# A change to a kernel

A Trainium2 kernel in raw Bass. Each change is traced through the code before it is run; then its result is given, and at the end why.

## The inputs

From the reference program:

~~~python
D_MODEL = 1024
BATCH = 1
SEQ = 256
DEPTH = 2
DEC_BATCH = 8
DEC_SEQ = 8
PAST_LEN = 1024
PAGE_SIZE = 128
N_MIXERS = 2
N_GDN_LAYERS = (DEPTH + 1) // 2
N_NSA_LAYERS = DEPTH // 2
RMS_EPS = 1e-6
GDN_QK_HEADS = 8
GDN_V_HEADS = 16
GDN_DK = 128
GDN_DV = 128
GDN_QK_DIM = GDN_QK_HEADS * GDN_DK
GDN_V_DIM = GDN_V_HEADS * GDN_DV
GDN_CONV_CH = 2 * GDN_QK_DIM + GDN_V_DIM
GDN_CONV_W = 4
GDN_CHUNK = 64
GDN_PROJ = GDN_CONV_CH + GDN_V_DIM + 2 * GDN_V_HEADS
NSA_HEADS = 16
NSA_KV_GROUPS = 4
NSA_GROUP_SIZE = NSA_HEADS // NSA_KV_GROUPS
NSA_DH = 64
NSA_Q_DIM = NSA_HEADS * NSA_DH
NSA_KV_DIM = NSA_KV_GROUPS * NSA_DH
NSA_N_KV = 6
NSA_N_GATES = 3
NSA_PROJ = NSA_Q_DIM + NSA_N_KV * NSA_KV_DIM + NSA_N_GATES * NSA_HEADS
CMP_STRIDE = 16
CMP_LEN = 2 * CMP_STRIDE
CMP_HIDDEN = 256
SEL_BLOCK = 64
SEL_TOPN = 8
WINDOW = 512
NSA_Q_BLOCK = 64
NEG_INF = -1e30
FORCE_SCORE = 1e9
D_FF = 2816
FFN_CONV_W = 3
kernel_name = "hybrid_gdn_nsa_convffn_step"
~~~

The reference program's inputs, by name, type and shape:

~~~text
x_prompt: float32 [1, 256, 1024]
x_sample: float32 [8, 8, 1024]
cache_nsa_kv: float32 [1, 80, 128, 4, 4, 64]
cache_nsa_win: float32 [1, 8, 512, 2, 4, 64]
state_gdn_s: float32 [1, 8, 16, 128, 128]
state_gdn_conv: float32 [1, 8, 3, 4096]
state_ffn_conv: float32 [2, 8, 2, 2816]
page_table: int32 [8, 8]
gdn_norm: float32 [1, 1024]
gdn_w_in: float32 [1, 1024, 6176]
gdn_conv_w: float32 [1, 4, 4096]
gdn_a_log: float32 [1, 16]
gdn_dt_bias: float32 [1, 16]
gdn_out_norm: float32 [1, 128]
gdn_w_out: float32 [1, 2048, 1024]
nsa_norm: float32 [1, 1024]
nsa_w_in: float32 [1, 1024, 2608]
nsa_cmp_pe: float32 [1, 2, 32, 64]
nsa_cmp_w1: float32 [1, 2, 32, 64, 256]
nsa_cmp_w2: float32 [1, 2, 256, 64]
nsa_w_out: float32 [1, 1024, 1024]
ffn_norm: float32 [2, 1024]
ffn_w_up: float32 [2, 1024, 5632]
ffn_conv_w: float32 [2, 3, 2816]
ffn_w_down: float32 [2, 2816, 1024]
final_norm: float32 [1024]
~~~

## The kernel

This version passes the check below. Parts that the changes do not touch are left out, as marked.

~~~python
from contextlib import ExitStack
import numpy as np
import concourse.bass as bass
from concourse import mybir
ALU = mybir.AluOpType
ACT = mybir.ActivationFunctionType
F32 = mybir.dt.float32
F32R = mybir.dt.float32r
I32 = mybir.dt.int32
AX = mybir.AxisListType
P = 128
D = 1024
KD = D // P
TP, NB, TQ = 256, 8, 8
TS = NB * TQ
T = TP + TS
EPS = 1e-6
QKH, VH, DK = 8, 16, 128
# ... lines 19 to 24 left out
NFT = FF // P
FW = 3
FP = FW - 1
HEADS, GROUPS, DH = 16, 4, 64
# ... lines 29 to 45 left out
RING = 4
SLOT = NFT * P
UNITS = {}
# ... lines 49 to 51 left out
    UNITS[_name] = (_at, _n)
    _at += _n
SPLITS = {}
# ... lines 55 to 57 left out
    SPLITS[_name] = (_at, _n)
# ... lines 59 to 62 left out
    parts, where, at = [], {}, 0
# ... lines 64 to 135 left out
        self.sem, self.order, self.at, self.first = sem, order, 0, len(order) if lag else 1 if loop else 0
        self.index = {name: n for n, name in enumerate(order)}
        assert len(self.index) == len(order)
    def step(self, name):
        assert self.order[self.at] == name, (name, self.order[self.at])
        self.at = (self.at + 1) % len(self.order)
        return 1
    def count(self, name, it=0):
        return it * len(self.order) + self.index[name] + 1 + self.first
# ... lines 145 to 148 left out
        self.low, self.high, self.cut, self.size, self.at = low, high, cut, size, 0
    def take(self, *dims, parts=P, off=None):
        n = int(np.prod(dims))
        if off is None:
            off = self.at
            self.at += n
        assert off + n <= self.size and (off >= self.cut or off + n <= self.cut), (off, n)
        ap = self.high[0:parts, off - self.cut:off - self.cut + n] if off >= self.cut else self.low[0:parts, off:off + n]
        return shaped(ap, dims)
# ... lines 158 to 164 left out
def build(nc, ins, outs, where, base_cols):
    ctx = ExitStack()
    with ctx:
        def sem(name):
            return ctx.enter_context(nc.semaphore(name))
        def steps(name, order, loop=False, lag=False):
            return Steps(sem(name), order, loop, lag)
        size, cut = 53072, 22840
# ... lines 173 to 176 left out
        psum = ctx.enter_context(nc.psum_tensor("psum", [P, 8, 512], F32))
        space = Space(sbuf_low, sbuf_high, cut, size)
# ... lines 179 to 188 left out
        ident, ones = const("ident"), const("ones")
# ... lines 190 to 217 left out
        ring_lo = [rounded(f"weights_low{j}", ring[j]) for j in range(RING)]
        hi_at = size - RING * KD * 256
        hi_ring = [rounded(f"weights_high{j}", space.take(KD * 256, off=hi_at + j * KD * 256)) for j in range(RING)]
# ... lines 221 to 227 left out
        hi_done, lo_done = sem("weights_high_part_done"), sem("weights_low_part_done")
        x_hi, x_lo = sem("activations_high_part_done"), sem("activations_low_part_done")
# ... lines 230 to 232 left out
        unit_done = sem("unit_done")
        lane_free = [sem(f"lane{l}_banks_free") for l in range(2)]
# ... lines 235 to 241 left out
        space.at = phase
# ... lines 243 to 255 left out
        for half in range(2):
# ... lines 257 to 287 left out
            pe.matmul(psum[:, SUM_BANK, 0:T], ones, rinv, start=True, stop=True).then_inc(pe_steps.sem, pe_steps.step("sum"))
# ... lines 289 to 370 left out
                self.pe_steps = steps(f"{name}_summed", ["sum"])
# ... lines 372 to 398 left out
                pe.matmul(psum[:, SUM_BANK, 0:T], ones, rinv, start=True, stop=True).then_inc(self.pe_steps.sem, self.pe_steps.step("sum"))
            def act_root(self, act):
                act.wait_ge(self.pe_steps.sem, self.pe_steps.count("sum"))
# ... lines 402 to 437 left out
        def stream(sp, name, source, only=None):
# ... lines 439 to 472 left out
        def low_part(eng, name, u, kn):
            w = UNITS[name][0] + u
            hi = (hi_wide if "down" in name else hi_ring)[w % RING]
# ... lines 476 to 478 left out
        def free_count(name, i, j, l):
            return lane_before[l][name] + 4 * i + j + 1
# ... lines 481 to 486 left out
        def bank(name, j, l):
            return psum[:, 2 * l + (UNITS[name][0] + j) % 2, :]
        def one(ap):
            return ap.rearrange("p o t -> p (o t)")
        def three_products(pe, out, w_hi, w_lo, x_hi_tile, x_lo_tile, first, last):
            pe.matmul(out, w_lo, x_hi_tile, start=first, stop=False)
            pe.matmul(out, w_hi, x_lo_tile, start=False, stop=False)
            return pe.matmul(out, w_hi, x_hi_tile, start=False, stop=last)
        def multiply_unit(pe, name, i, j, tile, high, low, kn, lanes=(0, 1), from_tile=None):
            w = UNITS[name][0] + j
            pe.wait_ge(lo_done, w + 4 * i + 1)
            lo, hi = ring_lo[w % RING], (hi_wide if "down" in name else hi_ring)[w % RING]
            for l in lanes:
                pe.wait_ge(lane_free[l], free_count(name, i, j, l))
                for k in range(kn):
                    if from_tile is not None and k >= from_tile and l == lanes[0]:
                        pe.wait_ge(x_lo, SPLITS[name][0] + k + 1)
                    last = three_products(pe, bank(name, j, l)[:, 0:T], tile(hi, k, l), tile(lo, k, l), high(k), low(k),
                                          k == 0, k == kn - 1)
                last.then_inc(half_done if l == 0 else unit_done, 1)
# ... lines 507 to 521 left out
        def single_tile(kn):
            return lambda sl, k, l: sl[:, 0:kn * P].rearrange("p (k n) -> p k n", k=kn)[:, k, :]
# ... lines 524 to 548 left out
        space.at = phase
        qkv = space.take(NCT, T)
        z = space.take(VH, T)
        core = space.at
# ... lines 553 to 653 left out
        def pool_gdn_in(pool):
# ... lines 655 to 657 left out
            for j in range(NCT):
# ... lines 659 to 662 left out
                pool.wait_ge(lane_free[l], read_count("gdn_in", 0, u, l))
# ... lines 664 to 677 left out
        space.at = core
# ... lines 679 to 726 left out
        def act_squares(act, a):
            if a >= 2:
                act.wait_ge(S4["pe"].sem, S4["pe"].count(f"sum{a - 2}"))
# ... lines 730 to 752 left out
        def dve_gates(dve):
# ... lines 754 to 777 left out
            dve.reciprocal(inv_qk, inv_qk).then_inc(dve_steps.sem, dve_steps.step("inv"))
# ... lines 779 to 792 left out
            def normed(a):
                dve.wait_ge(S4["pe"].sem, S4["pe"].count(f"wide{a}"))
# ... lines 795 to 816 left out
        def pe_square_sums(pe, a):
# ... lines 818 to 823 left out
            last.then_inc(S4["pe"].sem, S4["pe"].step(f"sum{a}"))
        def pe_spread(pe, a):
            if a == 0:
                pe.wait_ge(S4["dve"].sem, S4["dve"].count("inv"))
# ... lines 828 to 830 left out
            for c in range(4):
                r = slice(32 * c, 32 * c + 32)
                last = pe.matmul(psum[:, 4 + c, 0:T], ident[r, 32 * c + a:32 * c + a + 1].to_broadcast([32, P]), inv_qk[r, :], start=True, stop=True)
            last.then_inc(S4["pe"].sem, S4["pe"].step(f"wide{a}"))
        def pe_turn_gates(pe):
            pe.wait_ge(S4["dve"].sem, S4["dve"].count(f"out{VH - 1}"))
            for u, (c0, n) in enumerate(((0, P), (P, P), (TP, TS))):
                for c in range(4):
                    at = (u * 4 + c) * VH
                    pe.transpose(psum[0:n, 4, at:at + VH], rows4[:, c, c0:c0 + n], ident[0:VH, 0:VH])
            at = (2 * 4 + C_N) * VH
            pe.matmul(psum[TS:P, 4, at:at + VH], gx[1][:, TP:T], ident[0:VH, 0:VH], start=True, stop=True).then_inc(S4["pe"].sem, S4["pe"].step("turned"))
        space.at = scratch
        W3 = 3 * P
        kS = space.take(W3)
# ... lines 846 to 854 stand in the diff
            hd.append(h)
        ktok = space.take(3, P)
        kqmask = kmask_space[:, 0:NB * 2 * 32].rearrange("p (e b x c) -> p e b x c", e=2, b=4, x=2)
        for h in hd:
            h["P"] = h["bts"]
            h["Y"] = space.take(W3)
            h["dec"] = h["Y"][:, 0:T]
        ones_rounded = rounded("ones_rounded", const("spare")[:, 1300:1300 + P])
        row_src = [hd[h]["rows"][64 * h:64 * h + LOW_AT + VH] for h in range(2)]
        row_ones = [ones_rounded[64 * h:64 * h + LOW_AT + VH, :] for h in range(2)]
        o_heads = qkv[:, 2 * QKH:, :]
# ... lines 866 to 872 stand in the diff
        S5 = dict(
            pe=steps("core_pe", ["gram0", "gram"] + both(["rows"]) + ["ktok"]
                     + [f"{x}{k}" for k in range(1, SMALL) for x in ("cp", "cx")]
                     + [f"{x}{k}{h}" for k in range(SMALL, LEVELS) for x in "pxy" for h in range(2) if not (x == "x" and k == LEVELS - 1)]
                     + both(["vtok", "ks", "v0", "s1", "ks1", "v1", "s2", "o"]) + both(["snew"]), lag=True),
            dve=steps("core_dve", both(["bts", "d", "cd", "at1"]) + ["atc", "ya", "yb", "x0"] + both(["at2"])
                      + ["cp1"] + both(["qkd"]) + ["cx1", "cy1"] + both(["qd"]) + [f"{x}{k}" for k in range(2, SMALL) for x in ("cp", "cx", "cy")]
                      + both(["X", "Y"]) + [f"{x}{k}{h}" for k in range(SMALL, LEVELS) for x in "pxy" for h in range(2) if not (x == "x" and k == LEVELS - 1)]
                      + both(["rs", "vn0", "vns", "s1", "r1", "vn1", "s2", "row"]) + both(["snew"]), lag=True),
            act=steps("core_act", both(["egc", "dec"]) + ["ktok"] + both(["v", "kdec", "r"]) + both(["qs"]) + both(["o"]) + ["k", "q"], lag=True),
            pool=steps("core_pool", ["lo1", "kmask"] + [f"lo{m}" for m in range(2, 7)] + ["s0g0", "s0g1", "lo7", "spread0", "spread1", "lo0next"], lag=True))
        NC2 = 2 * NCMP
        UNITS_CMP = NB
        at = idle_at
        slot_at = [ring_at + j * SLOT for j in range(RING)]
# ... lines 888 to 890 left out
        assert SLOT - KD * 256 >= 3 * CHID and ring_at - columns_at >= 2 * CHID + 4 * DH
# ... lines 892 to 898 left out
        def piece(start, apart):
# ... lines 900 to 907 left out
        at = slot_at[3]
# ... lines 909 to 944 left out
        def load_out(sp, u):
            w = UNITS["gdn_out"][0] + u
            for dst, src in out_source(u, slot(w)):
                sp.dma_start(dst, src).then_inc(w_in[w % RING], 16)
        def sp_compress(sp):
# ... lines 950 to 957 left out
            def store_pair(g, v):
                i = g + 4 * v
                for h in range(2):
                    sp.wait_ge(S5["dve"].sem, S5["dve"].count(f"snew{h}", i))
                    sp.dma_start(new[bass.ds(2 * i + h, 1)].rearrange("o k b v -> (o k) b v"), hd[h]["S0"]).then_inc(state_out, 16)
                    sp.dma_start(first[bass.ds(2 * i + h, 1)].rearrange("o k v -> (o k) v"), hd[h]["S"][:, 1, :]).then_inc(state_out, 16)
# ... lines 964 to 979 left out
            sp.wait_ge(unit_done, W1_LOW[0][2])
            load_w1(0, 0)
            sp.wait_ge(unit_done, RAW_FRESH[0])
            load_raw(pages, 0, 0)
            for m in range(1, 5):
                sp.wait_ge(unit_done, W1_LOW[m][2])
                load_w1(0, m)
            sp.wait_ge(unit_done, RAW_FRESH[1])
# ... lines 988 to 991 left out
            for v in range(2):
# ... lines 993 to 1002 left out
                else:
                    for u, free in enumerate(("t3", "u2", "u4")):
# ... lines 1005 to 1010 left out
        def turn_rows(pe, u, m, first=False):
# ... lines 1012 to 1018 left out
            else:
                pe.wait_ge(C["act"].sem, c_count("act", f"c{m - 1}", u))
            for j in range(4):
                c0 = (j % 2) * P
                last = pe.transpose(psum[:, T_BANK, j * P:(j + 1) * P], raw[m // 4][:, 2 * (m % 4) + j // 2, c0:c0 + P], ident)
# ... lines 1024 to 1037 stand in the diff
                rows = (turned_low if part == "low_rows" else turned_high)[m % TURNED][:, 8 * half:8 * half + 4 * NC2]
                last = pe.matmul(psum[:, H_BANK[t], 0:4 * NC2], weights[:, t * P:(t + 1) * P], rows,
                                 start=(m == 0 and half == 0 and part == "low_weights"), stop=(m == 7 and half == 1 and part == "low_rows"))
                if part == "low_rows" and half == 1:
                    if t == 1:
                        done = C["pe"].step(f"u{m}")
                        if none_follows:
                            done += C["pe"].step(none_follows)
                        last.then_inc(C["pe"].sem, done)
                    elif m == 7:
                        last.then_inc(C["pe"].sem, C["pe"].step("h0"))
        def group_at(g):
            return (4 * (g % 2) + 2 * (g // 2)) * NCMP
        def compressed_rows(pe, u, v, last_unit=False):
# ... lines 1052 to 1068 left out
            last.then_inc(C["pe"].sem, 1 if last_unit else C["pe"].step("o_prev"))
        def copy_turned_rows(act, u, m, first=False, none_follow=()):
# ... lines 1071 to 1080 left out
            act.copy(turned_high[m % TURNED], turned[m % TURNED]).then_inc(C["act"].sem, step("r") + sum(C["act"].step(x) for x in none_follow))
# ... lines 1082 to 1090 left out
            else:
                for b in range(2):
                    ins_ = act.copy(cv_stage[:, b, :], psum[64 * b:64 * b + NCMP, T_BANK, 0:KV_DIM])
            ins_.then_inc(C["act"].sem, 1 if last_unit else C["act"].step("s_prev"))
        sq6 = qkv[:, 0:2 * QKH, :]
# ... lines 1096 to 1103 stand in the diff
            act.activation(sq6[:, 4 * a:4 * a + 4, :], o_heads[:, 4 * a:4 * a + 4, :], ACT.Square).then_inc(S6["act"].sem, S6["act"].step(f"sq{a}"))
        def pe_o_sums(pe, a):
            pe.wait_ge(S6["act"].sem, S6["act"].count(f"sq{a}"))
            if a == 0:
                pe.wait_ge(S5["dve"].sem, S5["dve"].count("qkd1", QKH - 1))
            for c in range(4):
                last = pe.matmul(psum[32 * c:32 * c + 32, 0, 0:T], pick_wide[:, 3 - a:35 - a], sq6[:, 4 * a + c, :], start=(a == 0), stop=(a == 3))
            last.then_inc(S6["pe"].sem, S6["pe"].step(f"sum{a}"))
        def dve_gated(dve, g):
            dve.wait_ge(S5["act"].sem, S5["act"].count("o1", 2 * g + 1))
            gate, o = z[:, 4 * g:4 * g + 4, :], o_heads[:, 4 * g:4 * g + 4, :]
            dve.scalar_tensor_tensor(out=gate, in0=o, scalar=out_norm, in1=gate, op0=ALU.mult, op1=ALU.mult).then_inc(
                S6["dve"].sem, S6["dve"].step(f"gated{g}"))
        state_in, state_out, pads = sem("states_in"), sem("states_out"), sem("core_pads")
        GQ_BANK, A_BANK, B_BANK = 0, (1, 3), (2, 4)
        G_COLS, Q_COLS = slice(P * 3, P * 3 + TS), slice(P * 3 + TS, P * 4)
        STATES = 64
# ... lines 1121 to 1129 left out
                pe_core_pair(pe, i, 1)
            pe_core_pair(pe, 7, 1, "last")
            compressed_rows(pe, 7, 1, last_unit=True)
        def pe_core_pair(pe, i, v, place=None):
            first = place == "first"
# ... lines 1135 to 1143 stand in the diff
                for c0, n in chunk[:2]:
                    last = pe.matmul(psum[:, GQ_BANK, b * TP + c0:b * TP + c0 + n], kS[:, c0:c0 + P], rhs[:, c0:c0 + n], start=True, stop=True)
            last.then_inc(pe_steps.sem, pe_steps.step("gram0"))
            turn_rows(pe, i, 1)
            fill(0, 1)
# ... lines 1149 to 1152 left out
            for q, banks in ((0, A_BANK), (1, B_BANK)):
# ... lines 1154 to 1157 left out
            fill(1, 4)
# ... lines 1159 to 1161 left out
                compressed_rows(pe, i - 1, before)
            pe.wait_ge(dve_steps.sem, dve_steps.count("bts1", i))
            for u in range(3):
                last = pe.transpose(psum[:, B_BANK[1], u * P:(u + 1) * P], kS[:, u * P:(u + 1) * P], ident)
            last.then_inc(pe_steps.sem, pe_steps.step("ktok"))
# ... lines 1167 to 1188 stand in the diff
                    d = hd[h]
                    pe.wait_ge(dve_steps.sem, dve_steps.count(f"Y{h}" if k == SMALL else f"x{k - 1}{h}", i))
                    for c0, n in chunk[:2]:
                        last = pe.matmul(psum[:, A_BANK[h], c0:c0 + n], d["at"][:, c0:c0 + P], d["X"][:, c0:c0 + n], start=True, stop=True)
                    last.then_inc(pe_steps.sem, pe_steps.step(f"p{k}{h}"))
                fill(22 if k == SMALL else 23, 23 if k == SMALL else 24)
# ... lines 1195 to 1201 left out
                for h in range(2):
# ... lines 1203 to 1206 left out
                    for c0, n in chunk[:2]:
                        last = pe.matmul(psum[:, B_BANK[h], c0:c0 + n], d["P"][:, c0:c0 + P], d["Y"][:, c0:c0 + n], start=True, stop=True)
# ... lines 1209 to 1240 left out
            for h in range(2):
# ... lines 1242 to 1244 left out
                pe.matmul(psum[:, B_BANK[h], 0:P], d["kdec"][:, 0, :], d["vn"][:, 0, :], start=True, stop=True).then_inc(pe_steps.sem, pe_steps.step(f"s1{h}"))
            turn_rows(pe, i, 7)
            for h in range(2):
                d = hd[h]
                pe.wait_ge(dve_steps.sem, dve_steps.count(f"s1{h}", i))
                pe.matmul(psum[:, B_BANK[h], P:2 * P], kS[:, P:2 * P], d["S"][:, 0, :], start=True, stop=True).then_inc(pe_steps.sem, pe_steps.step(f"ks1{h}"))
            fill(27, 28)
            for h in range(2):
                d = hd[h]
                pe.wait_ge(dve_steps.sem, dve_steps.count(f"r1{h}", i))
                pe.matmul(psum[:, B_BANK[h], 2 * P:3 * P], d["Y"][:, P:2 * P], d["R"][:, 1, :], start=True, stop=True).then_inc(pe_steps.sem, pe_steps.step(f"v1{h}"))
# ... lines 1256 to 1258 left out
            for h in range(2):
                d = hd[h]
                pe.wait_ge(dve_steps.sem, dve_steps.count(f"vn1{h}", i))
                pe.matmul(psum[:, B_BANK[h], 3 * P:4 * P], d["kdec"][:, 1, :], d["vn"][:, 1, :], start=True, stop=True).then_inc(pe_steps.sem, pe_steps.step(f"s2{h}"))
# ... lines 1263 to 1272 left out
            for h in range(2):
                d = hd[h]
                pe.wait_ge(pool_steps.sem, pool_steps.count(f"spread{h}", i))
# ... lines 1276 to 1281 left out
        def act_core(act):
            act.sem_inc(S5["act"].sem, S5["act"].first - 2)
            act.sem_inc(C["act"].sem, C["act"].first - 2)
            act.sem_inc(state_out, 16)
# ... lines 1286 to 1298 left out
        def take(act, i, x):
            if x == "k":
                return act.copy(kS[:, 0:T], one(qkv[:, bass.ds(QKH + i, 1), :]))
            return act.copy(qS, one(qkv[:, bass.ds(i, 1), :]))
        def act_core_pair(act, g, i, v, place=None):
            act_steps, dve_steps, pe_steps = S5["act"], S5["dve"], S5["pe"]
            copy_turned_rows(act, i, 1, none_follow=("s_prev",) if place == "first" else ())
            for h in range(2):
                act.wait_ge(pe_steps.sem, pe_steps.count(f"rows{h}", i))
                act.wait_ge(S5["pool"].sem, S5["pool"].all_before(i))
                act.activation(hd[h]["egc"], psum[:, A_BANK[h], 0:T], ACT.Exp).then_inc(act_steps.sem, act_steps.step(f"egc{h}"))
# ... lines 1310 to 1317 left out
            act.copy(ktok, psum[:, B_BANK[1], 0:W3].rearrange("p (u c) -> p u c", u=3)).then_inc(act_steps.sem, act_steps.step("ktok"))
# ... lines 1319 to 1321 left out
            for h in range(2):
                act.copy(hd[h]["v"][:, 0:T], one(qkv[:, bass.ds(2 * QKH + 2 * i + h, 1), :])).then_inc(act_steps.sem, act_steps.step(f"v{h}"))
            copy_turned_rows(act, i, 3)
            act.wait_ge(act_steps.sem, act_steps.count("ktok", i))
            for h in range(2):
                for u in range(3):
                    last = act.activation(hd[h]["kdec"][:, u, :], ktok[:, u, :], ACT.Copy, scale=gtok[:, u, C_E, bass.ds(2 * i + h, 1)])
                last.then_inc(act_steps.sem, act_steps.step(f"kdec{h}"))
# ... lines 1330 to 1352 left out
            if place == "last":
# ... lines 1354 to 1356 left out
                act.wait_ge(S6["pe"].sem, S6["pe"].count("sum3"))
                act.wait_ge(S5["dve"].sem, S5["dve"].count("Y1", i))
                act.activation(root_o, psum[:, 0, 0:T], ACT.Sqrt, bias=eps_col, scale=1.0 / DK).then_inc(S6["act"].sem, S6["act"].step("root"))
# ... lines 1360 to 1367 left out
        def dve_core(dve):
            dve_steps, pe_steps, act_steps, pool_steps = S5["dve"], S5["pe"], S5["act"], S5["pool"]
            dve.sem_inc(dve_steps.sem, dve_steps.first - 4)
            dve.memset(kS[:, T:W3], 0.0).then_inc(pads, 1)
            for h in range(2):
                rows_of(dve, 0, h).then_inc(dve_steps.sem, 2)
            for h in hd:
                for name in ("v", "at", "bts", "Y"):
                    dve.memset(h[name][:, T:W3], 0.0).then_inc(pads, 1)
            dve.wait_ge(pads, 9)
            for h in hd:
                dve.tensor_copy(h["qkd"][TS:P, TP:T], ident[TS:P, TS:P]).then_inc(pads, 1)
# ... lines 1380 to 1384 left out
            dve.reciprocal(inv_o, root_o).then_inc(S6["dve"].sem, S6["dve"].step("inv"))
        def dve_core_pair(dve, i, col, is_last=False):
                dve_steps, pe_steps, act_steps, pool_steps = S5["dve"], S5["pe"], S5["act"], S5["pool"]
                for h in range(2):
                    dve.wait_ge(pe_steps.sem, pe_steps.count(f"rows{h}", i))
                    dve.tensor_tensor(hd[h]["bts"][:, 0:T], psum[:, B_BANK[h], 0:T], const("strict3"), ALU.mult).then_inc(dve_steps.sem, dve_steps.step(f"bts{h}"))
                for h in range(2):
                    dve.wait_ge(act_steps.sem, act_steps.count(f"egc{h}", i))
# ... lines 1393 to 1403 left out
                    dve.tensor_tensor(hd[h]["at"][:, 0:TP], psum[:, GQ_BANK, 0:TP], hd[h]["dec"][:, 0:TP], ALU.mult)
                    dve.tensor_tensor(hd[h]["at"][:, TP:T], psum[:, A_BANK[0], G_COLS], hd[h]["dec"][:, TP:T], ALU.mult).then_inc(dve_steps.sem, dve_steps.step(f"at1{h}"))
# ... lines 1406 to 1418 left out
                dve.transpose(compact[1], compact[2]).then_inc(dve_steps.sem, dve_steps.step("x0"))
                for h in range(2):
                    dve.tensor_tensor(hd[h]["at"][:, 0:T], hd[h]["at"][:, 0:T], hd[h]["bts"][:, 0:T], ALU.mult).then_inc(dve_steps.sem, dve_steps.step(f"at2{h}"))
                for k in range(1, SMALL):
                    nc_ = 3 if k < 3 else 2
                    out_of = lambda b: psum[:, b, 0:192].rearrange("p (h c j) -> p h c j", h=2, c=3)[:, :, 0:nc_, :]
                    dve.wait_ge(pe_steps.sem, pe_steps.count(f"cp{k}", i))
                    if k < 3:
                        dve.tensor_tensor(six(compact[3]), six(psum[:, B_BANK[0], 0:192]), const(f"block_level{k}").unsqueeze(1).to_broadcast([P, 6, 32]),
                                          ALU.mult).then_inc(dve_steps.sem, dve_steps.step(f"cp{k}"))
                    else:
                        for h in range(2):
                            last = dve.tensor_tensor(P_c[:, h, 0:2, :], out_of(B_BANK[0])[:, h], const(f"block_level{k}").unsqueeze(1).to_broadcast([P, 2, 32]), ALU.mult)
                        last.then_inc(dve_steps.sem, dve_steps.step(f"cp{k}"))
                    if k == 1:
                        for h in range(2):
                            dve.tensor_tensor(hd[h]["qkd"][0:TS, TP:T], psum[0:TS, A_BANK[0], Q_COLS], hd[h]["dec"][0:TS, TP:T], ALU.mult)
                            dve.tensor_tensor(hd[h]["qkd"][:, 0:TP], psum[:, GQ_BANK, TP:2 * TP], hd[h]["dec"][:, 0:TP], ALU.mult).then_inc(dve_steps.sem, dve_steps.step(f"qkd{h}"))
                    dve.wait_ge(pe_steps.sem, pe_steps.count(f"cx{k}", i))
                    dve.tensor_tensor(X_c[:, :, 0:nc_, :], X_c[:, :, 0:nc_, :], out_of(B_BANK[1]), ALU.subtract).then_inc(dve_steps.sem, dve_steps.step(f"cx{k}"))
                    dve.wait_ge(dve_steps.sem, dve_steps.count(f"cx{k}", i))
                    dve.transpose(compact[2], compact[1]).then_inc(dve_steps.sem, dve_steps.step(f"cy{k}"))
                    if k == 1:
                        for h in range(2):
                            dve.tensor_tensor(hd[h]["qd"][:, P:TP], qS[:, P:TP], hd[h]["egc"][:, P:TP], ALU.mult).then_inc(dve_steps.sem, dve_steps.step(f"qd{h}"))
                own = const("own_block").rearrange("p (q j) -> p q j", q=4)
                dve.wait_ge(dve_steps.sem, dve_steps.count(f"cy{SMALL - 1}", i))
                for x, (nm, part, m) in enumerate((("X", X_c, 2), ("Y", Y_c, 3))):
                    for h in range(2):
                        dve.tensor_tensor(hd[h][nm][:, 0:m * P].rearrange("p (c q j) -> p c q j", c=m, q=4), part[:, h, 0:m, :].unsqueeze(2).to_broadcast([P, m, 4, 32]),
                                          own.unsqueeze(1).to_broadcast([P, m, 4, 32]), ALU.mult).then_inc(dve_steps.sem, dve_steps.step(f"{nm}{h}"))
                for k in range(SMALL, LEVELS):
                    n = TP
                    for h in range(2):
                        dve.wait_ge(pe_steps.sem, pe_steps.count(f"p{k}{h}", i))
                        pair = lambda ap: ap.rearrange("p (a b) -> p a b", a=2)
                        dve.tensor_tensor(pair(hd[h]["P"][:, 0:n]), pair(psum[:, A_BANK[h], 0:n]),
                                          const(f"level{k}").unsqueeze(1).to_broadcast([P, 2, P]), ALU.mult).then_inc(dve_steps.sem, dve_steps.step(f"p{k}{h}"))
# ... lines 1457 to 1474 left out
                for h in range(2):
                    dve.wait_ge(pe_steps.sem, pe_steps.count(f"s1{h}", i))
                    dve.tensor_copy(hd[h]["S"][:, 0, :], psum[:, B_BANK[h], 0:P]).then_inc(dve_steps.sem, dve_steps.step(f"s1{h}"))
# ... lines 1478 to 1481 left out
                for h in range(2):
                    dve.wait_ge(pe_steps.sem, pe_steps.count(f"v1{h}", i))
                    dve.tensor_copy(hd[h]["vn"][:, 1, :], psum[:, B_BANK[h], 2 * P:3 * P]).then_inc(dve_steps.sem, dve_steps.step(f"vn1{h}"))
                if is_last:
                    dve_gated(dve, 1)
                for h in range(2):
                    dve.wait_ge(pe_steps.sem, pe_steps.count(f"s2{h}", i))
                    dve.wait_ge(dve_steps.sem, dve_steps.count(f"s1{h}", i))
                    dve.wait_ge(state_out, STATES * i + 16)
                    dve.scalar_tensor_tensor(out=hd[h]["S"][:, 1, :], in0=hd[h]["S"][:, 0, :], scalar=hd[h]["egc"][:, TP - 1:TP],
                                                    in1=psum[:, B_BANK[h], 3 * P:4 * P], op0=ALU.mult, op1=ALU.add).then_inc(dve_steps.sem, dve_steps.step(f"s2{h}"))
# ... lines 1493 to 1516 left out
        def pool_core_stored(pool):
            pool.wait_ge(state_out, STATES * QKH + 16)
            for v in range(2):
                pool.wait_ge(cmp_out[v], 8 * UNITS_CMP + 16)
        def split_w1(pool, v, m):
            pool.wait_ge(w1_piece_in[m], 32 * (v + 1))
            if v == 0:
                pool.wait_ge(unit_done, W1_HIGH[m][2])
# ... lines 1525 to 1536 left out
        def load_states(pool, i):
            st = ins["state_gdn_s"].rearrange("l b h k v -> (l h) k b v")
            pool.wait_ge(state_out, STATES * i + 16)
            for h in range(2):
                pool.dma_start(hd[h]["S0"], st[bass.ds(2 * i + h, 1)].rearrange("o k b v -> (o k) b v")).then_inc(state_in, 16)
        def pool_core_pair(pool, i, v, split=False, is_last=False, is_first=False):
            def low_part_of(m):
                if split or is_first and m >= 5:
                    split_w1(pool, v, m)
                low_rows(pool, i, m).then_inc(pool_steps.sem, pool_steps.step(f"lo{m}"))
# ... lines 1547 to 1551 left out
            for x, src in ((0, kS), (1, qS)):
                four = const("col_seq").rearrange("p (b c) -> p b c", b=NB)[:, 0:4, 0:32]
                last = pool.tensor_tensor(kqmask[:, :, :, x, :], four.unsqueeze(1).to_broadcast([P, 2, 4, 32]),
                                          src[:, TP:T].rearrange("p (e c) -> p e c", e=2).unsqueeze(2).to_broadcast([P, 2, 4, 32]), ALU.mult)
# ... lines 1556 to 1562 left out
            for h in range(2):
                pool.wait_ge(pe_steps.sem, pe_steps.count(f"ks{h}", i))
                pool.tensor_tensor(hd[h]["S0"], hd[h]["S0"],
                                   hd[h]["egc"][:, TP + TQ - 1:T:TQ].unsqueeze(2).to_broadcast([P, NB, P]), ALU.mult).then_inc(pool_steps.sem, pool_steps.step(f"s0g{h}"))
            low_part_of(7)
            for h in range(2):
                pool.wait_ge(dve_steps.sem, dve_steps.count(f"vns{h}", i))
                pool.tensor_tensor(hd[h]["spread"][0:TS], hd[h]["vn"][0:TS, 2, :].unsqueeze(1).to_broadcast([TS, 4, P]),
                                   const("tok_four", TS).unsqueeze(2).to_broadcast([TS, 4, P]), ALU.mult).then_inc(pool_steps.sem, pool_steps.step(f"spread{h}"))
            if not is_last:
                low_rows(pool, i + 1, 0).then_inc(pool_steps.sem, pool_steps.step("lo0next"))
        space.at = scratch
# ... lines 1575 to 1584 stand in the diff
            high_part(act, "gdn_out", 0, 2, VH)
# ... lines 1586 to 1604 stand in the diff
                if j:
                    dve.wait_ge(x_hi, SPLITS["gdn_out"][0] + j)
                    dve.tensor_tensor(o_lo[:, j - 1, :], z[:, j - 1, :], o_hi[:, j - 1, :], ALU.subtract).then_inc(x_lo, 1)
            low_part(dve, "gdn_out", 2, VH)
            norm_f0.dve_adding(dve, VH)
            norm_f0.dve_inverse(dve)
        def pe_add(pe, name, high, low, kn, from_tile=None):
            w0, n = UNITS[name]
            pe.wait_ge(x_lo, split_count(name) if from_tile is None else SPLITS[name][0] + from_tile)
            with pe.Fori(0, n // 4) as i:
                for j in range(4):
                    multiply_unit(pe, name, i, j, single_tile(kn), high, low, kn, lanes=(1,), from_tile=from_tile)
        def add_tile(dve, name, j):
            dve.wait_ge(unit_done, product_count(name, 0, j, 1))
            dve.tensor_tensor(xT[:, j, :], xT[:, j, :], bank(name, j, 1)[:, 0:T], ALU.add).then_inc(lane_free[1], 1)
        def ffn_stage(l, norm, next_norm):
# ... lines 1621 to 1626 left out
            assert space.at <= wide_at
# ... lines 1628 to 1641 left out
            def tile(sl, k, lane):
                return sl[:, 0:KD * 256].rearrange("p (k g n) -> p k g n", k=KD, g=2)[:, k, lane, :]
# ... lines 1644 to 1649 left out
            def pe(eng):
# ... lines 1651 to 1671 left out
                else:
                    eng.wait_ge(rows_copied, len(ROWS) + 1)
                    for j in range(8):
                        multiply_unit(eng, down, 0, j, single_tile(NFT), lambda k: hidden_hi[:, k, :], lambda k: hidden_lo[:, k, :], NFT,
                                      lanes=(1,), from_tile=NFT - 2 if j == 0 else None)
                        if j:
                            fin["pe_turn"](eng, j - 1)
            def act(eng):
# ... lines 1680 to 1691 left out
                for u in range(NFT):
                    eng.wait_ge(lane_free[0], taken(u))
# ... lines 1694 to 1716 left out
            def dve(eng):
                def product(u):
                    eng.wait_ge(silu_done.sem, silu_done.count(f"silu{u}"))
                    eng.wait_ge(lane_free[1], read_count(up, 0, u, 1))
                    eng.tensor_tensor(hid[:, u, :], sil[u % 2], hid[:, u, :], ALU.mult).then_inc(product_done.sem, product_done.step(f"product{u}"))
                def take_up(u):
                    eng.wait_ge(unit_done, product_count(up, 0, u, 1))
                    eng.tensor_tensor(hid[:, u, :], bank(up, u, 1)[:, 0:T], rinv, ALU.mult).then_inc(lane_free[1], 1)
                def take_gate(u):
# ... lines 1726 to 1730 left out
                    eng.tensor_tensor(padded(xp, FP)[:, :, FP:FP + TQ], seqs(src[:, TP:T]), seqs(rinv[:, TP:T]), ALU.mult).then_inc(lane_free[0], 1)
                def hidden_low(u):
                    eng.wait_ge(x_hi, SPLITS[down][0] + u + 1)
                    eng.scalar_tensor_tensor(out=hidden_lo[:, u, :], in0=hid[:, u, :], scalar=1.0, in1=hidden_hi[:, u, :], op0=ALU.mult, op1=ALU.subtract).then_inc(x_lo, 1)
# ... lines 1735 to 1758 left out
            def pool(eng):
                for u in range(NFT):
# ... lines 1761 to 1763 left out
                    eng.wait_ge(lane_free[0], taken(u))
# ... lines 1765 to 1771 left out
        def nsa_stages():
# ... lines 1773 to 2144 left out
            def pe_compressed_scores(pe, it):
                for g in range(GROUPS):
                    lo = slice(64 * (g % 2), 64 * (g % 2) + DH)
# ... lines 2148 to 2388 left out
                dve.wait_ge(a.sem, a.count("is", it))
# ... lines 2390 to 2394 left out
                dve.tensor_tensor(cmpe, cmpe, table("earlier", n14), ALU.mult).then_inc(a.sem, a.step("eqe"))
# ... lines 2396 to 2483 left out
                dve.reciprocal(sm[:, 1:3], sm[:, 1:3]).then_inc(ds.sem, ds.step("inv"))
                dve.wait_ge(ds.sem, ds.count("inv", i))
# ... lines 2486 to 2529 left out
            def prompt_out(eng, kind):
                for n, (tb, half) in enumerate(out_blocks):
                    if n % 2 == (kind == "act"):
                        eng.wait_ge(AO["pe"].sem, AO["pe"].count(f"g{n}"))
                        (eng.tensor_copy if kind == "dve" else eng.copy)(
                            hT[:, 4 * half:4 * half + 4, tb * P:(tb + 1) * P], psum[:, n, :].rearrange("p (a b) -> p a b", a=4)).then_inc(AO[kind].sem, AO[kind].step(f"g{n}"))
            def act_out(act):
# ... lines 2537 to 2541 left out
                for n in range(4):
                    if n >= 2:
                        act.wait_ge(unit_done, UNITS["nsa_out"][0] + n - 1)
# ... lines 2545 to 2548 left out
            def pe_out(pe):
                for n in range(4):
                    multiply_unit(pe, "nsa_out", 0, n, pair_tile, lambda k: out_hi[:, k, :], lambda k: out_lo[:, k, :], KD,
                                  from_tile=0 if n == 0 else None)
            def dve_out(dve):
# ... lines 2554 to 2556 left out
                for k in range(KD):
                    dve.wait_ge(x_hi, SPLITS["nsa_out"][0] + k + 1)
                    dve.tensor_tensor(out_lo[:, k, :], hT[:, k, :], out_hi[:, k, :], ALU.subtract).then_inc(x_lo, 1)
                for n in range(1, 4):
                    low_part(dve, "nsa_out", n, KD * 2)
                for n in range(4):
                    for l in range(2):
                        dve.wait_ge(tile_done[l], product_count("nsa_out", 0, n, l))
                        x = xT[:, 2 * n + l, :]
                        dve.tensor_tensor(x, x, bank("nsa_out", n, l)[:, 0:T], ALU.add).then_inc(lane_free[l], 1)
                        dve.wait_ge(lane_free[l], lane_before[l]["nsa_out"] + n + 3)
# ... lines 2568 to 2577 left out
        def final_stage():
# ... lines 2579 to 2586 left out
            def pe_turn(pe, k):
                pe.wait_ge(x_hi, SPLITS["final"][0] + k + 1)
# ... lines 2589 to 2652 left out
        def _(sp):
# ... lines 2654 to 2675 left out
            for u in range(1, 24):
                if u >= RING:
                    sp.wait_ge(unit_done, u - RING + 1)
                for dst, src in gdn_source(u, slot(u)):
                    sp.dma_start(dst, src).then_inc(w_in[u % RING], 16)
# ... lines 2681 to 2687 left out
            for u in range(3, UNITS["gdn_out"][1]):
                if u >= RING:
                    sp.wait_ge(unit_done, UNITS["gdn_out"][0] + u - RING + 1)
# ... lines 2691 to 2698 left out
        def _(pe):
# ... lines 2700 to 2702 left out
            pe_gdn_in(pe)
            pe.drain().then_inc(stage_closed, 2)
            pe.sem_inc(C["pe"].sem, C["pe"].first - 1)
            turn_rows(pe, 0, 0, first=True)
            pe.wait_ge(stage_closed, 4 * 3)
            pe_core(pe)
# ... lines 2709 to 2715 stand in the diff
            project(pe)
            pe.drain().then_inc(stage_closed, 1)
            pe.wait_ge(stage_closed, 4 * 7)
            rows(pe)
            pe.drain().then_inc(stage_closed, 1)
# ... lines 2721 to 2843 left out
~~~

## The check

Each version is built for the chip and then run in the instruction-level simulator with its race detector on. The run must end, and the outputs must be finite and agree with the reference within bounds. A version can fail by a data race, a semaphore race, a deadlock, NaN or inf, wrong values, a read of memory that it has not written, or a refusal by the build. The simulator fills memory that was never written with NaN and refuses most reads of bytes that still belong to an earlier tile.

## Change 1, to the kernel above

~~~diff
--- before.py
+++ after.py
@@ -846,9 +846,10 @@
         qS = space.take(T)
         hd = []
         for _ in range(2):
+            states = dict(S=space.take(2, P), S0=space.take(NB, P))
             start = space.at
-            h = dict(X=space.take(T), v=space.take(W3), at=space.take(W3), bts=space.take(W3), egc=space.take(T),
-                     qkd=space.take(T), qd=space.take(T), kdec=space.take(3, P), S=space.take(2, P), S0=space.take(NB, P))
+            h = dict(states, X=space.take(T), v=space.take(W3), at=space.take(W3), bts=space.take(W3), egc=space.take(T),
+                     qkd=space.take(T), qd=space.take(T), kdec=space.take(3, P))
             h["spread"] = space.take(NB // 2, P, off=start)
             h["rows"] = rounded(f"head_rows{len(hd)}", space.take(2, T, off=space.at))
             h["R"], h["vn"] = space.take(3, P), space.take(3, P)
@@ -866,7 +867,9 @@
         SMALL, LEVELS = 5, 7
         head_size = 320 + 3 * W3 + 3 * T + W3 + 2 * P + NB * P + 6 * P
         pair_of = lambda at, n: space.take(2, head_size, off=scratch + W3 + T)[:, :, at:at + n].rearrange("p h (c q j) -> p h c q j", q=4, j=32)
-        at_blocks, bts_blocks = pair_of(T + W3, W3), pair_of(T + 2 * W3, W3)
+        states_size = 2 * P + NB * P
+        at_blocks, bts_blocks = pair_of(states_size + T + W3, W3), pair_of(states_size + T + 2 * W3, W3)
+        assert hd[0]["S0"].offset + cut + NB * P <= hi_at
         compact = [const("spare")[:, 192 * x:192 * (x + 1)] for x in range(4)]
         at_c, X_c, Y_c, P_c = (x.rearrange("p (h c j) -> p h c j", h=2, c=3) for x in compact)
         both = lambda names: [f"{x}{h}" for x in names for h in range(2)]
@@ -1024,14 +1027,16 @@
             last.then_inc(C["pe"].sem, C["pe"].step(f"t{m}" if m else "t0next") if m or not first else 1)
         HIGH_FIRST = ([(t, half, part) for t in range(2) for half in range(2) for part in ("low_weights", "high_weights")]
                       + [(t, half, "low_rows") for t in range(2) for half in range(2)])
-        def hidden_part(pe, u, v, n, none_follows=None):
+        def hidden_part(pe, u, v, n, none_follows=None, next_ready=None):
             m, piece = n // 4, n % 4
             if piece == 0:
                 pe.wait_ge(w1_split, 8 * v + m + 1)
                 pe.wait_ge(C["act"].sem, c_count("act", f"r{m}", u))
                 if m == 0:
                     pe.wait_ge(C["act"].sem, c_count("act", "h1", u - 1))
-            for t, half, part in HIGH_FIRST[3 * piece:3 * piece + 3]:
+            for x, (t, half, part) in enumerate(HIGH_FIRST[3 * piece:3 * piece + 3]):
+                if x == (1 if piece == 2 else 2) and next_ready is not None:
+                    next_ready()
                 if part == "low_rows" and t == 0 and half == 0:
                     pe.wait_ge(S5["pool"].sem, low_rows_count(m, u))
                 weights = half_of((w1_low if part == "low_weights" else w1_high)[m], half)
@@ -1096,8 +1101,9 @@
         inv_o = qkv[:, 0, :]
         root_o = const("spare")[:, 0:T]
         root_warm = const("spare")[0:1, T:T + 1]
-        SPREAD_BANKS = (0, 1, 4, 5)
-        S6 = dict(pe=steps("gate_norm_pe", [f"sum{a}" for a in range(4)] + [f"wide{a}" for a in range(4)]),
+        SPREAD_BANKS = (0, 1, 4, 5, 6, 7)
+        AHEAD_O = len(SPREAD_BANKS)
+        S6 = dict(pe=steps("gate_norm_pe", [f"sum{a}" for a in range(4)] + [f"wide{j}" for j in range(VH)]),
                   act=steps("gate_norm_act", [f"sq{a}" for a in range(4)] + ["root"]),
                   dve=steps("gate_norm_dve", [f"gated{g}" for g in range(4)] + ["inv"] + [f"out{j}" for j in range(VH)]))
         def act_o_squares(act, a):
@@ -1135,9 +1141,11 @@
             before = 0 if place != "first" and (v == 0 or isinstance(i, int) and i == 4) else 1
             pe_steps, dve_steps, act_steps, pool_steps = S5["pe"], S5["dve"], S5["act"], S5["pool"]
             chunk = [(0, P), (P, P), (TP, TS)]
-            def fill(lo, hi):
+            def fill(lo, hi, next_ready=None):
                 for n in range(lo, hi):
-                    hidden_part(pe, i, v, n, {("first", 3): "o_prev", ("last", 27): "t0next"}.get((place, n)))
+                    hidden_part(pe, i, v, n, {("first", 3): "o_prev", ("last", 27): "t0next"}.get((place, n)), next_ready if n == hi - 1 else None)
+            def chain_ready(name):
+                return lambda: pe.wait_ge(dve_steps.sem, dve_steps.count(name, i))
             pe.wait_ge(act_steps.sem, act_steps.count("q", i - 1))
             pe.wait_ge(dve_steps.sem, dve_steps.count("qkd1", i - 1))
             for rhs, b in ((kS, 0), (qS, 1)):
@@ -1167,22 +1175,20 @@
             turn_rows(pe, i, 2, first=first)
             fill(4, 10)
             turn_rows(pe, i, 3)
-            fill(10, 12)
             pe.wait_ge(act_steps.sem, act_steps.count("ktok", i))
+            fill(10, 12, chain_ready("x0"))
             for k in range(1, SMALL):
                 blocks_of = [(h, c) for h in range(2) for c in range(3 if k < 3 else 2)]
-                for name, bank, a, b, ready in (("cp", B_BANK[0], at_c, X_c, "x0" if k == 1 else f"cy{k - 1}"), ("cx", B_BANK[1], Y_c, P_c, f"cp{k}")):
-                    pe.wait_ge(dve_steps.sem, dve_steps.count(ready, i))
-                    pe.matmul(psum[0:32, bank, 4 * P - 8:4 * P], compact[1 if name == "cp" else 3][:, 0:32], ident[:, 0:8], start=True, stop=True)
+                for name, bank, a, b in (("cp", B_BANK[0], at_c, X_c), ("cx", B_BANK[1], Y_c, P_c)):
                     for h, c in blocks_of:
                         for q in range(4):
                             r = slice(32 * q, 32 * q + 32)
                             last = pe.matmul(psum[r, bank, 32 * (3 * h + c):32 * (3 * h + c) + 32], a[r, h, c, :], b[r, h, c, :], start=True, stop=True)
                     last.then_inc(pe_steps.sem, pe_steps.step(f"{name}{k}"))
                     n = 12 + 2 * (k - 1) + (name == "cx")
-                    fill(n, n + 1)
                     if n in (13, 17):
                         turn_rows(pe, i, 4 if n == 13 else 5)
+                    fill(n, n + 1, chain_ready(f"cp{k}" if name == "cp" else f"cy{k}") if n < 19 else None)
             fill(20, 22)
             for k in range(SMALL, LEVELS):
                 for h in range(2):
@@ -1575,10 +1581,10 @@
         o_hi = rounded("gated_high", o_heads)
         o_lo = rounded("gated_low", z)
         def act_gate_norm(act):
-            act.wait_ge(state_out, STATES * QKH + 16)
             high_part(act, "gdn_out", 0, 0, VH, free=True)
             for j in range(VH):
-                if j == 4:
+                if j == 5:
+                    act.wait_ge(state_out, STATES * QKH + 16)
                     high_part(act, "gdn_out", 0, 1, VH, free=True)
                 act.wait_ge(S6["dve"].sem, S6["dve"].count(f"out{j}"))
                 act.copy(o_hi[:, j, :], z[:, j, :]).then_inc(x_hi, 1)
@@ -1586,19 +1592,34 @@
             norm_f0.act_adding(act, VH)
             norm_f0.act_root(act)
         def pe_gate_norm(pe):
-            for a in range(4):
-                pe.wait_ge(S6["dve"].sem, S6["dve"].count(f"out{4 * a - 1}" if a else "inv"))
-                for c in range(4):
-                    r = slice(32 * c, 32 * c + 32)
-                    last = pe.matmul(psum[:, SPREAD_BANKS[c], 0:T], ident[r, 32 * c + a:32 * c + a + 1].to_broadcast([32, P]), inv_o[r, :], start=True, stop=True)
-                last.then_inc(S6["pe"].sem, S6["pe"].step(f"wide{a}"))
+            def spread(j):
+                a, c = j // 4, j % 4
+                r = slice(32 * c, 32 * c + 32)
+                pe.wait_ge(S6["dve"].sem, S6["dve"].count(f"out{j - AHEAD_O}" if j >= AHEAD_O else "inv"))
+                pe.matmul(psum[:, SPREAD_BANKS[j % AHEAD_O], 0:T], ident[r, 32 * c + a:32 * c + a + 1].to_broadcast([32, P]), inv_o[r, :],
+                          start=True, stop=True).then_inc(S6["pe"].sem, S6["pe"].step(f"wide{j}"))
+            for j in range(AHEAD_O):
+                spread(j)
+            w = UNITS["gdn_out"][0]
+            tile = single_tile(VH)
+            pe.wait_ge(lo_done, w + 1)
+            pe.wait_ge(lane_free[1], free_count("gdn_out", 0, 0, 1))
+            for k in range(VH):
+                pe.wait_ge(x_lo, SPLITS["gdn_out"][0] + k + 1)
+                last = three_products(pe, bank("gdn_out", 0, 1)[:, 0:T], tile(hi_ring[w % RING], k, 1), tile(ring_lo[w % RING], k, 1),
+                                      o_hi[:, k, :], o_lo[:, k, :], k == 0, k == VH - 1)
+                if k + AHEAD_O < VH:
+                    spread(k + AHEAD_O)
+            last.then_inc(unit_done, 1)
+            for u in range(1, UNITS["gdn_out"][1]):
+                multiply_unit(pe, "gdn_out", u // 4, u % 4, single_tile(VH), lambda k: o_hi[:, k, :], lambda k: o_lo[:, k, :], VH, lanes=(1,))
         def dve_gate_norm(dve):
             dve_steps = S6["dve"]
             for xp in xpg:
                 dve.memset(xp[:, 0:GP], 0.0)
             for j in range(VH + 1):
                 if j < VH:
-                    dve.wait_ge(S6["pe"].sem, S6["pe"].count(f"wide{j // 4}"))
+                    dve.wait_ge(S6["pe"].sem, S6["pe"].count(f"wide{j}"))
                     dve.tensor_tensor(z[:, j, :], z[:, j, :], psum[:, SPREAD_BANKS[j % 4], 0:T], ALU.mult).then_inc(dve_steps.sem, dve_steps.step(f"out{j}"))
                 if j in (0, 6):
                     low_part(dve, "gdn_out", j // 6, VH)
@@ -2709,7 +2730,6 @@
             pe.drain().then_inc(stage_closed, 1)
             pe.wait_ge(stage_closed, 4 * 4)
             pe_gate_norm(pe)
-            pe_add(pe, "gdn_out", lambda k: o_hi[:, k, :], lambda k: o_lo[:, k, :], VH, from_tile=0)
             pe.sem_inc(stage_closed, 1)
             ffns[0]["pe"](pe)
             pe.sem_inc(stage_closed, 1)
~~~

### Trace

1. Hunks in order.
 - hd: S and S0 move to the front of each head's block, before X.
 - at_blocks/bts_blocks offsets gain states_size, and an assert on S0 against hi_at is added.
 - hidden_part gains next_ready, a wait placed between its matmuls.
 - SPREAD_BANKS goes from (0,1,4,5) to (0,1,4,5,6,7), AHEAD_O = 6, and S6 pe steps become wide0..wide15.
 - fill/chain_ready: the wait callback is passed to the last piece.
 - Core loop: the waits on x0/cp/cy move into fills, the small ident matmul goes, turn_rows 4 and 5 move ahead of fill 13 and 17, and the ktok wait moves ahead of fill(10,12).
 - act_gate_norm: the state_out wait moves to j == 5.
 - pe_gate_norm: spreads are interleaved with unit 0 of gdn_out, then units 1 onward.
 - dve_gate_norm: the wait becomes wide{j}.
 - The pe_add call for gdn_out is removed.

2. Head layout. States take 2·128 + 8·128 = 1280 columns, which is states_size. X has T = 320 and v has W3 = 384, so "at" starts at 1280+320+384 and bts one W3 later. Both match `states_size + T + W3` and `states_size + T + 2 * W3`. head_size = 320+1152+960+384+256+1024+768 = 4864 is an unchanged sum, since nothing was added. spread is taken at `start`, now after the states, so its 512 columns cover X and part of v as before. S0 is not under it.

3. Does any wait in the compact chain get lost? `fill(10, 12, chain_ready("x0"))` hands the callback to n = 11, piece 3, where x == 2 triggers it before the last matmul. cp1 is therefore issued after the x0 wait. After cp1, n = 12 runs chain_ready("cp1") at x == 2, so cx1 is behind cp1. After cx1, n = 13 waits for cy1, so cp2 follows it. Middle trip k = 3: n = 16 waits cp3, n = 17 waits cy3. Last trip k = 4: n = 18 waits cp4, and n = 19 passes None. The next consumer of that level is the SMALL loop, which waits on `Y{h}`. Piece 2 has n = 14 and 18, with the wait at x == 1; that is still inside the fill. Every old wait is kept ahead of its consumer.

4. Step order asserts. Moving turn_rows 4 ahead of fill(13,14) moves t4 before piece 1 of m = 3, and u3 steps only at piece 3 (n = 15). The same holds for t5 and n = 17, with u4 at 19. The order of steps on C["pe"] is unchanged. The removed matmul carried no increment, so no count shifts.

5. Moved ktok wait: PE had stepped its own "ktok" before turn_rows 2. ACT's ktok copy needs that and the printed items before it, not fill 10 or 11. No cycle is visible.

6. Moved state_out wait. high_part of unit 0 now writes its ring slot while state stores may be in flight. The assert covers only hd[0]["S0"]. Whether hd[1]'s states reach the ring depends on scratch, and where pool_core_stored stands against the stage close is left out. This stays open and carries little weight.

7. Step names in the gate norm. pe steps wide0..wide5 in the first loop, then wide6 to wide15 for k = 0..9: sixteen in order. `sum3` still precedes them. No assert fires.

8. Liveness. spread(6) comes after k = 0, which needs x_lo base+1, given by DVE at j = 1. DVE at j = 6 needs wide6. spread(15) follows k = 9, needing x_lo base+10 from DVE at j = 10. ACT at j = 5 writes unit 1's high part, which DVE's low_part at j = 6 wants. DVE does not have to pass j = 6 for ACT to reach it, as out4 suffices. No deadlock.

9. gdn_out products use lanes=(1,), so bank() gives 2 + parity: banks 2 and 3. Spread banks 0, 1, 4, 5, 6, 7 are disjoint from those. The 6 and 7 are core banks of an earlier stage, behind `stage_closed, 4 * 4`. The product operands o_hi and o_lo at k are covered by x_lo, whose DVE step itself waited for x_hi.

10. Do writer and reader of the spreads use the same bank? PE writes `psum[:, SPREAD_BANKS[j % AHEAD_O], 0:T]`, i.e. j % 6. DVE reads, in a line left as context, `psum[:, SPREAD_BANKS[j % 4], 0:T]`. By hand:
 - j = 0..3: both use 0, 1, 4, 5.
 - j = 4: PE writes bank 6, DVE reads bank 0.
 - j = 5: PE writes bank 7, DVE reads bank 1.
 - j = 6: PE writes bank 0, DVE reads bank 4.
 - j = 12: PE bank 0, DVE bank 0, an accidental match.
 - j = 15: PE bank 5, DVE bank 5.
 The tuple grew and the reader kept the modulus 4. For j = 4, DVE multiplies head 4 by head 0's inverse root, or by head 6's.

11. Is that also unordered? spread(6) writes bank 0 after `count(f"out{0}")` and after x_lo base+1, which DVE posts once out1 is issued. DVE's out4 reads bank 0 after waiting only for wide4, which PE stepped long before wide6. Nothing makes wide6 wait for out4, and nothing makes out4 wait for wide6. So a PE write and a DVE read of the same bytes of bank 0 are unordered. spread(7) into bank 1 (waits out1, x_lo base+2) against out5 is the same, and spread(8) into bank 4 (waits out2) against out6, which waits only wide6, likewise. The Trainium skill's PSUM page says a TensorE write and a VectorE read in one bank and quadrant must be guarded by semaphore, or they collide. The missing order holds on every schedule.

12. Remaining: units 1 onward call multiply_unit with i = u // 4, j = u % 4, giving lo_done base + u + 1. Unit 0 increments unit_done once, as before. These agree.

13. Weighing: the core hunks hold together. The gate norm has a mismatched modulus, giving both wrong values and an unordered write and read of banks 0, 1 and 4. With the race detector on, the run should stop at the race, before any output is compared. The forecast is a data race between DVE's out4/out5 reads and PE's wide6/wide7 writes. Wrong values would be the fallback.

Verdict before the run: it fails with a data race (chance of passing: 3 in 100).

### Result

The version failed with a data race.

~~~text
PsumBankConflict: PSUM bank conflict (core 0): DVE READ(psum) and the earlier PE WRITE(psum) both use PSUM bank 0, partitions 0-31, and nothing orders them: the earlier instruction is PE instruction #4577 and engine DVE is only synchronized with PE instructions through #4572.
Prior Instruction I-6183 :  PE Matmult wait:S[gate_norm_dve]>=6 out=[dt.float32@psum_set:[[4096, 128], [1, 320]]] in=[dt.float32@sbuf_stages_set+1936520:[[30232, 32], [1, 320]], dt.float32@sbuf_resident_set+1461825:[[22840, 32], [0, 128]]] start_tensor_calc=True stop_tensor_calc=True tile_size=(32, 128) tile_position=(64, 0)  update:S[gate_norm_pe]++1
Current Instruction I-13772 : DVE TensorTensor wait:S[gate_norm_pe]>=9 out=[dt.float32@sbuf_stages_set+13192:[[30232, 128], [1, 320]]] in=[dt.float32@sbuf_stages_set+13192:[[30232, 128], [1, 320]], dt.float32@psum_set:[[4096, 128], [1, 320]]] op=AluOpType.mult  update:S[gate_norm_dve]++1
~~~

## Trying a fix

Steps 10 and 11 found it. PE's wait of `gate_norm_dve` >=6 is out0, so it is spread(6) into bank 0; DVE's wait of `gate_norm_pe` >=9 is wide4, so it is out4, still reading `SPREAD_BANKS[j % 4]`. The reader must use the writer's modulus, `AHEAD_O`.

~~~diff
--- before.py
+++ after.py
@@ -1621,5 +1621,5 @@
                 if j < VH:
                     dve.wait_ge(S6["pe"].sem, S6["pe"].count(f"wide{j}"))
-                    dve.tensor_tensor(z[:, j, :], z[:, j, :], psum[:, SPREAD_BANKS[j % 4], 0:T], ALU.mult).then_inc(dve_steps.sem, dve_steps.step(f"out{j}"))
+                    dve.tensor_tensor(z[:, j, :], z[:, j, :], psum[:, SPREAD_BANKS[j % AHEAD_O], 0:T], ALU.mult).then_inc(dve_steps.sem, dve_steps.step(f"out{j}"))
                 if j in (0, 6):
                     low_part(dve, "gdn_out", j // 6, VH)
~~~

With j % 6 on both sides, out{j} reads the bank that wide{j} filled, and spread(j + 6) overwrites it only after out{j}. That orders every reuse and restores the right inverse root. No count or space total moves. The remaining risk is a fault hidden so far: the later `state_out` wait, where the second head's states may lie under a `hi_ring` slot, since `scratch` is not printed. The run got as far as out4 without such a report, which weighs for a pass. Chance of passing: 88 in 100.

The patched version passed the check.

Writer and reader now use the same modulus, and the check passes; the patched version was not run on a chip. It cures the fault, adds no wait, and gives up no part of the change. The printed code shows no other `j % 4` reader of `SPREAD_BANKS`. The later `state_out` wait and the moved waits of the core loop passed along with it, but no run tested either alone, so neither is proven.

## Why change 1 failed

Before the change four spread banks served four heads at a time. PE rewrote them only after `count(f"out{4 * a - 1}")`, so a read with `j % 4` was right and ordered. The change kept that read for six banks.

The deciding rule, that a TensorE write and a VectorE read in one bank and quadrant must be ordered, comes from the message and from the Trainium skill's page "PSUM — Partial Sum Buffer".

A chip would be harmed (not run): by the code, when out4 reads bank 0 it holds head 0's or head 6's factors, never head 4's. That page adds that an unguarded pair can raise a collision error and return wrong data.

The trace in hindsight. The forecast before the first run was right. Step 10 decided it by putting PE's `j % 6` beside DVE's `j % 4`, and step 11 found the pair that the run reported. Recounted, the banks for j = 4, 5, 6, 12 and 15 hold, as do the waits. Step 6 left the moved `state_out` wait open, and step 9 rested partly on left-out lines about the earlier stage. The patched version keeps both parts and passes this check, but the lines that place `scratch` are left out, so the text cannot show why. The list of banks in steps 11 and 13 is incomplete: bank 5 has the same fault, since spread(9) waits out3 and out7 waits only wide7. The wrong values of step 10 are a second effect of the same line, and the patched line removes both.

To carry over. When a ring of PSUM banks grows, check that the writer, the reader and the wait that frees a bank all use the new length, including reader lines that the diff shows only as context.
